# A change to a kernel

A Trainium2 kernel in Tile. Each change is traced through the code before it is run; then its result is given, and at the end why.

## The inputs

From the reference program:

~~~python
D_MODEL = 1024
BATCH = 1
SEQ = 2048
DEPTH = 1
CHUNK = 64
MEM_LEN = 256
FOX_HEADS = 8
FOX_HEAD_DIM = 64
FOX_WIDTH = FOX_HEADS * FOX_HEAD_DIM
POOL_WIDTH = D_MODEL - FOX_WIDTH
POOL_WINDOWS = (2, 4, 8, 16)
POOL_GROUPS = len(POOL_WINDOWS)
POOL_GROUP_DIM = POOL_WIDTH // POOL_GROUPS
IN_COLS = 3 * FOX_WIDTH + POOL_WIDTH + FOX_HEADS
MEM_HEADS = 4
MEM_HEAD_DIM = 128
MEM_WIDTH = MEM_HEADS * MEM_HEAD_DIM
D_FF = ((-(-8 * D_MODEL // 3) + 255) // 256) * 256
Q_BLOCK = 128
EPS = 1e-6
kernel_name = "fox_pool_hybrid_encoder"
_drawn_inputs = setup_inputs
def setup_inputs(seed: int = 0) -> dict:
    key = jax.random.key(seed)
    ks = jax.random.split(key, 24)
    f32 = jnp.float32
    D = D_MODEL
    def nrm(k, shape, fan_in):
        return jax.random.normal(k, shape, f32) * (fan_in ** -0.5)
    def gain(k, shape):
        return 1.0 + 0.05 * jax.random.normal(k, shape, f32)
    return {
        "x": jax.random.normal(ks[0], (BATCH, SEQ, D), f32),
        "mem": jax.random.normal(ks[1], (BATCH, MEM_LEN, D), f32),
        "g_mix": gain(ks[2], (DEPTH, D)),
        "w_in": nrm(ks[3], (DEPTH, D, IN_COLS), D),
        "b_forget": 3.0 + 0.5 * jax.random.normal(ks[4], (DEPTH, FOX_HEADS), f32),
        "g_q_fox": gain(ks[5], (DEPTH, FOX_HEAD_DIM)),
        "g_k_fox": gain(ks[6], (DEPTH, FOX_HEAD_DIM)),
        "w_pool": nrm(ks[7], (DEPTH, POOL_GROUPS, POOL_GROUP_DIM, POOL_GROUP_DIM), POOL_GROUP_DIM),
        "pool_scale": gain(ks[8], (DEPTH, POOL_WIDTH)),
        "w_out": nrm(ks[9], (DEPTH, D, D), D),
        "g_mem_q": gain(ks[10], (DEPTH, D)),
        "g_mem_kv": gain(ks[11], (DEPTH, D)),
        "w_mem_q": nrm(ks[12], (DEPTH, D, MEM_WIDTH), D),
        "w_mem_kv": nrm(ks[13], (DEPTH, D, 2 * MEM_WIDTH), D),
        "g_q_mem": gain(ks[14], (DEPTH, MEM_HEAD_DIM)),
        "g_k_mem": gain(ks[15], (DEPTH, MEM_HEAD_DIM)),
        "w_mem_out": nrm(ks[16], (DEPTH, MEM_WIDTH, D), MEM_WIDTH),
        "g_ffn": gain(ks[17], (DEPTH, D)),
        "w_gate_up": nrm(ks[18], (DEPTH, D, 2 * D_FF), D),
        "w_down": nrm(ks[19], (DEPTH, D_FF, D), D_FF),
    }
def setup_inputs(seed=0):
    import zlib
    import numpy as np
    out = dict(_drawn_inputs(seed))
    spreads = {}
    factors = {'g_q_fox': 6.075,
     'g_k_fox': 5.966,
     'g_mem_q': 8.0,
     'g_mem_kv': 8.0,
     'g_q_mem': 8.0,
     'g_k_mem': 8.0,
     'g_ffn': 8.0}
    for name, (base, spread) in spreads.items():
        noise = np.random.default_rng([zlib.crc32(name.encode()), seed]).standard_normal(out[name].shape)
        drawn = base * np.exp(spread * noise) if base else spread * noise
        out[name] = __import__('jax').numpy.asarray(drawn.astype(out[name].dtype))
    for name, factor in factors.items():
        out[name] = (out[name] * factor).astype(out[name].dtype)
    return out
~~~

## The kernel

This version passes the check below. Parts that the changes do not touch are left out, as marked.

~~~python
from contextlib import ExitStack
import concourse.bass as bass
import concourse.tile as tile
from concourse import mybir
from concourse.masks import make_identity
from concourse._compat import with_exitstack
F32 = mybir.dt.float32
F32R = mybir.dt.float32r
AF = mybir.ActivationFunctionType
ALU = mybir.AluOpType
AX = mybir.AxisListType
PSUM = bass.MemoryType.PSUM
DRAM = bass.MemoryType.DRAM
P = 128
S = 2048
D = 1024
KD = D // P
NT = S // P
# ... lines 19 to 25 left out
MW = MH * P
FF = 2816
NF = FF // P
# ... lines 29 to 33 left out
def block_kernel(ctx: ExitStack, tc: tile.TileContext, x, xT, memT, cols, rows, w_qkvf, w_p, w_pool, w_out,
                 w_mem_q, w_mem_kv, w_mem_out, w_gu, w_down, g_ffn_row, out):
    nc = tc.nc
    EN = mybir.EngineType
    in_order = lambda *more: tc.manual_schedule(engines={EN.PE, *more})
    act, dve, pool, pe, sp = nc.scalar, nc.vector, nc.gpsimd, nc.tensor, nc.sync
    def opened(stack, name, bufs=1, **kw):
# ... lines 41 to 43 left out
    def sub_hi(lo, src, hi, eng=None):
        (eng or dve).tensor_tensor(out=lo, in0=src, in1=f(hi), op=ALU.subtract)
    def mm3(ps, st, mv, first, last, goes_on=False):
        (sh, sl), (mh, ml) = st, mv
        pe.matmul(ps, lhsT=sh, rhs=mh, start=first, stop=False, skip_group_check=goes_on)
        pe.matmul(ps, lhsT=sh, rhs=ml, start=False, stop=False, skip_group_check=goes_on)
        pe.matmul(ps, lhsT=sl, rhs=mh, start=False, stop=last, skip_group_check=goes_on)
# ... lines 51 to 58 left out
    dr = opened(ctx, "dr", space=DRAM)
# ... lines 60 to 91 left out
    h2d = [dr.tile([P, D], F32, name=f"h2d{n}") for n in range(NT)]
    xTk = xT.rearrange("(k p) t -> p k t", p=P)
    B = 256
# ... lines 95 to 102 left out
    class Slots:
# ... lines 104 to 106 left out
        def take(self, dt):
            n = self.free.pop(0)
            return n, self.pl.tile(self.shape, dt, tag=f"{self.name}{n}", name=f"{self.name}{n}", bufs=1)
    xsl = Slots(xp, [P, 2, B], "xl", 9)
    xlow = []
    def x_load(b, src=xTk, qs=range(4)):
        while len(xlow) > 4:
            xsl.free.append(xlow.pop(0))
        tiles = []
# ... lines 116 to 120 left out
    def x_split(tiles, part=None, qs=range(4)):
        for q in qs:
# ... lines 123 to 125 left out
            if part is not None:
                sq = xp.tile([P, 2, B], F32, tag="xsq", name="xsq", bufs=2)[:] if q else part
                act.activation(sq, raw[:], AF.Square, scale=1.0 / 32.0)
                if q:
                    pool.tensor_tensor(out=part, in0=part, in1=sq, op=ALU.add)
            m, lo = xsl.take(F32R)
            sub_hi(lo[:], raw[:], hi[:])
            xsl.free.append(n)
            xlow.append(m)
            tiles[q] = hi, lo
    def x_part(tiles, k):
        return tuple(t_[:, k % 2] for t_ in tiles[k // 2])
    def x_parts(tiles):
        return tuple(zip(*(x_part(tiles, k) for k in range(KD))))
    def split_gain(hi, lo, raw, gain):
        act.activation(hi, raw, AF.Copy, scale=gain)
        dve.scalar_tensor_tensor(out=lo, in0=raw, scalar=gain, in1=f(hi), op0=ALU.mult, op1=ALU.subtract)
    def split(hi, lo, raw, gain=None, eng=None):
        if gain is None:
            act.copy(hi, raw)
            sub_hi(lo, raw, hi, eng)
        else:
            split_gain(hi, lo, raw, gain)
# ... lines 149 to 153 left out
    with ExitStack() as c0:
# ... lines 155 to 157 left out
        def token_sums(part):
            ssp = tpp.tile([P, 2], F32, tag="ss", name="ss", bufs=1)
            for j in range(2):
                for c in range(2):
                    pe.matmul(ssp[:, j:j + 1], lhsT=part[:, c, j * P:(j + 1) * P], rhs=ones[:, 0:1], start=c == 0,
# ... lines 163 to 170 left out
        first = in_order(EN.DVE, EN.Activation, EN.Pool, EN.SP)
        first.__enter__()
# ... lines 173 to 178 left out
        def load_kv(k):
            wk[k] = w_in_hi(k, F32)[:, :2 * MW]
            sp.dma_start(wk[k], w_mem_kv[k * P:(k + 1) * P, :])
        def split_kv(k):
            t_ = slab(k % 3, dt=F32R)
            hi, lo = t_[:, :2 * MW], t_[:, 2 * MW:]
            split(hi, lo, wk[k], g_mem_kv[:, k:k + 1])
            return hi, lo
        def load_w_in(k):
            n, raw = wsl.take(F32) if k < KD - 1 else (None, slab(3))
            w_raw[k] = n, raw[:, :QKVF]
            sp.dma_start(w_raw[k][1], w_qkvf[k * P:(k + 1) * P, :])
        def split_w_in(k):
            n, raw = w_raw[k]
            whi[k] = w_in_hi(k, F32R)
            wlo[k] = wsl.take(F32R)[1]
            split(whi[k][:], wlo[k][:], raw, g_mix[:, k:k + 1])
            wsl.free.append(n)
# ... lines 197 to 201 left out
        mpart = xp.tile([P, 2, B], F32, tag="part", name="part", bufs=1)
        mr = cst.tile([P, 2], F32, name="mr")
        for k in range(KD):
# ... lines 205 to 210 left out
            for m in range(2):
                ms_ = slice(m * P, (m + 1) * P)
                for a in range(2):
                    as_ = slice(a * MW, (a + 1) * MW)
                    mm3(kv[m][a][:], (mh[:, ms_], ml[:, ms_]), (wh[:, as_], wl[:, as_]), k == 0, k == KD - 1)
# ... lines 216 to 224 left out
            if k == 5:
                part = xp.tile([P, 2, B], F32, tag="part", name="part", bufs=1)
                x_split(xt, part[:])
# ... lines 228 to 232 left out
        mks, msk = ([zp.tile([P, MH, P], F32, tag="st", name="mks", bufs=4) for _ in range(2)] for _ in range(2))
# ... lines 234 to 236 left out
        for n in range(2, 4):
            sp.dma_start(mkvd[n], f(mkv[n]))
        kvs.close()
        def mem_key_norms():
            for m in range(2):
                act.activation(msk[m][:], mks[m][:], AF.Square)
                ms = zp.tile([P, MH], F32, tag="mkms", name="mkms", bufs=2)
                dve.tensor_reduce(out=ms[:], in_=msk[m][:], axis=AX.X, op=ALU.add)
# ... lines 245 to 248 left out
        def mem_keys():
            for m in range(2):
# ... lines 251 to 253 left out
                ms_ = slice(m * P, (m + 1) * P)
                split_gain(mkh[:, :, ms_], mkl[:, :, ms_], tp[:], gk_mem)
            for n in range(2):
                sp.dma_start(mkvd[n], f(mkv[n]))
        with ExitStack() as c1:
            zpp = opened(xstack, "zpp", space=PSUM)
            def project(i, j, hs, ls, ns, k_outer=False):
                zps = {n: zpp.tile([P, ZB], F32, tag="z", name="zps", bufs=4) for n in ns}
                ts = slice(j * P, (j + 1) * P)
                for k, n in ([(k, n) for k in range(KD) for n in ns] if k_outer else [(k, n) for n in ns for k in range(KD)]):
                    sl = slice(n * ZB, (n + 1) * ZB)
                    mm3(zps[n][:], (hs[k][:, ts], ls[k][:, ts]), (whi[k][:, sl], wlo[k][:, sl]), k == 0, k == KD - 1)
# ... lines 266 to 271 left out
            ssp = token_sums(part)
# ... lines 273 to 277 left out
            def normed_heads(i, z):
# ... lines 279 to 283 left out
                sp.dma_start(vd[:, :, i, :].rearrange("h p c -> p h c"), vq[:, :1024].rearrange("p (h c) -> p h c", h=H))
                dve.tensor_tensor(out=fl[:, :, i], in0=z[:, 1536:1544], in1=bfor, op=ALU.add)
# ... lines 286 to 289 left out
                dve.tensor_reduce(out=ms[:], in_=qf, axis=AX.X, op=ALU.add)
# ... lines 291 to 304 left out
            def to_heads(i, zr, qs):
                for q in qs:
# ... lines 307 to 312 left out
                    sp.dma_start(qkT[q][:, :, i * P:(i + 1) * P].rearrange("h p t -> p h t"), st[:])
            wp = opened(lstack, "wp")
            def project_p(hs, ls, zs, ks):
                per = NG // len(zs)
                for k, g in ([(k, g) for k in ks for g in range(NG)] if per == 1 else
                             [(k, g) for g in range(NG) for k in ks]):
                    mm3(zs[g // per][:, g % per], (wph[k][:, g * P:(g + 1) * P], wpl[k][:, g * P:(g + 1) * P]),
                        (hs[k], ls[k]), k == 0, k == KD - 1)
            def load_w_p(pl, k):
# ... lines 322 to 324 left out
                sp.dma_start(w_raw[k], w_p[k * P:(k + 1) * P, :])
            def split_w_p(k):
                split(wph[k][:], wpl[k][:], w_raw[k], g_mix[:, k:k + 1])
# ... lines 328 to 330 left out
            for b in range(NB):
                hs, ls = x_parts(xt)
                for j in range(2):
# ... lines 334 to 340 left out
                    else:
# ... lines 342 to 346 left out
                        if j == 0:
                            ssp = token_sums(part)
                        zps.update(project(i, j, hs, ls, range(1, 4)))
# ... lines 350 to 356 left out
                    if j == 0:
                        if b + 1 < NB:
                            part = xp.tile([P, 2, B], F32, tag="part", name="part", bufs=1)
                            x_split(xt, part[:])
# ... lines 361 to 365 left out
            zs = [zpp.tile([P, 2, B], F32, tag="z", name="zp", bufs=4) for _ in range(NG)]
            to_heads(NT - 2, zr, (3,))
# ... lines 368 to 377 left out
            to_heads(NT - 1, zr, range(4))
            first.__exit__(None, None, None)
    cdr = cd[:].rearrange("(h i) t -> h (i t)", h=H)
    def load_values(h):
        v = hp.tile([P, NT, P], F32R, tag="v", name="v", bufs=2)
        sp.dma_start(f(v[:]), vd[h])
        return v
    def load_head(h, pl, queue=sp):
# ... lines 386 to 393 left out
    with xstack:
        wq_ = opened(xstack, "wo_pool", side="right")
        pt = opened(xstack, "pt", side="right")
        def load_split(pl, src, name, eng=None):
            hi = pl.tile([P, 512], F32R, name=name + "h")
            lo = pl.tile([P, 512], F32R, name=name + "l")
            raw = zp.tile([P, 4, P], F32, tag="st", name="wr", bufs=4)
            sp.dma_start(raw[:] if len(src.shape) == 3 else raw[:].rearrange("p a c -> p (a c)"), src)
            split(hi[:], lo[:], raw[:].rearrange("p a c -> p (a c)"), eng=eng)
            return hi, lo
# ... lines 404 to 415 left out
        def windows(b, zs, rb, prev):
            pT = pt.tile([P, NG, HIS + B], F32, tag="pT", name="pT", bufs=2)
            if prev is None:
                pool.memset(pT[:, :, :HIS], 0.0)
            else:
                dve.tensor_copy(pT[:, :, :HIS], prev[:, :, B:B + HIS])
            per = NG // len(zs)
            for i, z in enumerate(zs):
# ... lines 424 to 427 left out
            for st in range(NG):
# ... lines 429 to 431 left out
                dve.tensor_tensor(out=nx[:, st:, lead:], in0=cur[:, st:, lead:],
                                   in1=cur[:, st:, lead - sh:HIS + B - sh], op=ALU.add)
                dve.scalar_tensor_tensor(out=mixed[:, st], in0=nx[:, st, HIS:], scalar=1.0 / (2 * sh),
                                         in1=pT[:, st, HIS:], op0=ALU.mult, op1=ALU.subtract)
                if b == 0:
                    dve.tensor_tensor(out=mixed[:, st, :HIS], in0=nx[:, st, HIS:2 * HIS], in1=pinv[:, st],
                                      op=ALU.mult)
                    dve.tensor_tensor(out=mixed[:, st, :HIS], in0=mixed[:, st, :HIS], in1=pT[:, st, HIS:2 * HIS],
                                      op=ALU.subtract)
# ... lines 441 to 446 left out
        def pooled(mxh, mxl):
            poh = pt.tile([P, NG, B], F32R, tag="poh", name="poh")
            pol = pt.tile([P, NG, B], F32R, tag="pol", name="pol")
            for i in range(2):
                op = zpp.tile([P, 2, B], F32, tag="z", name="op", bufs=4)
                for j in range(2):
                    g = 2 * i + j
                    mm3(op[:, j], (wph2[:, g], wpl2[:, g]), (mxh[:, g], mxl[:, g]), True, True)
# ... lines 455 to 458 left out
        def out_pool(b, poh, pol):
            for j in range(2):
                i = 2 * b + j
                ts = slice(j * P, (j + 1) * P)
                xr = pt.tile([P, D], F32, tag="xr", name="xr", bufs=4)
                sp.dma_start(xr[:], x[i * P:(i + 1) * P, :])
                for a in range(2):
                    ps = tpp.tile([P, 512], F32, tag="tp", name="oo", bufs=3)
                    for g in range(NG):
                        mm3(ps[:], (poh[:, g, ts], pol[:, g, ts]), (wop[g, a][0][:], wop[g, a][1][:]),
                            g == 0, g == NG - 1)
                    as_ = slice(a * 512, (a + 1) * 512)
                    dve.tensor_tensor(out=xr[:, as_], in0=ps[:], in1=xr[:, as_], op=ALU.add)
                pool.dma_start(h1d[i][:], xr[:])
        def cumulated():
            HN = H * NT
# ... lines 475 to 480 left out
            dve.scalar_tensor_tensor(out=e[:], in0=mn[:], scalar=2.0, in1=flv, op0=ALU.mult, op1=ALU.subtract)
            act.activation(e[:], e[:], AF.Exp)
            act.activation(e[:], e[:], AF.Ln, bias=ones[:, 0:1], scale=1.0)
            dve.tensor_tensor(out=e[:], in0=mn[:], in1=e[:], op=ALU.subtract)
            tots = pt.tile([P, H, NT], F32, name="tots")
            car = pt.tile([P, H, NT], F32, name="car")
# ... lines 487 to 490 left out
            for i in range(1, NT):
                pool.tensor_tensor(out=car[:, :, i:i + 1], in0=car[:, :, i - 1:i], in1=tots[:, :, i - 1:i], op=ALU.add)
            yield
            loc = tpp.tile([P, HN], F32, tag="ss", name="loc", bufs=1)
            pe.matmul(loc[:], lhsT=utri[:], rhs=e[:], start=True, stop=True)
            dve.tensor_tensor(out=e[:], in0=loc[:], in1=car[:].rearrange("p h i -> p (h i)"), op=ALU.add)
            yield
# ... lines 498 to 500 left out
            sp.dma_start(cd[:], mn[:])
            yield
        with in_order():
            prev, mxs, pos, cum = None, {}, {}, cumulated()
            for n in range(NB + 2):
                if n < NB:
# ... lines 507 to 509 left out
                    else:
                        zs = [zpp.tile([P, 2, B], F32, tag="z", name="zp", bufs=4) for _ in range(2)]
# ... lines 512 to 523 left out
                    if 1 <= n <= 3:
                        next(cum)
                    prev, *mxs[n] = windows(n, zs, rb, prev)
                if n == 5:
                    head0 = load_head(0, hpa)
                if n == NB:
                    lstack.close()
                    hp = opened(hps, "hp")
                    v0 = load_values(0)
                if n - 2 >= 0:
                    out_pool(n - 2, *pos.pop(n - 2))
                if 0 <= n - 1 < NB:
                    pos[n - 1] = pooled(*mxs.pop(n - 1))
# ... lines 537 to 545 left out
    def load_cat(i):
        c = hp.tile([P, NT, P], F32R, tag="v", name="v", bufs=2)
        cats[i] = c[:, :NG], c[:, NG:2 * NG], f(c[:, 2 * NG:3 * NG])
        sp.dma_start(cats[i][2], catT[i // 4][:, i % 4 * P:(i % 4 + 1) * P].rearrange("(k p) t -> p k t", p=P))
    def split_cat(i):
        hi, lo, raw = cats[i]
        dve.tensor_copy(hi, raw)
        sub_hi(lo, raw, hi)
    with ExitStack() as c0:
# ... lines 555 to 560 left out
        def later(n, fn):
            due.append([n, fn])
# ... lines 563 to 568 left out
        def score_items(unit):
# ... lines 570 to 574 left out
            for q in range(4):
# ... lines 576 to 578 left out
                unit["rows"].append(s)
                cm = hp.tile([P, 512], F32, tag="cm", name="cm", bufs=3)
                w_ = (q + 1) * P
                pool.affine_select(out=cm[:, :w_], in_=cb[:, 512 * b:512 * b + w_], pattern=[[-1, w_]],
                                   compare_op=ALU.is_ge, fill=BIG, base=q * P, channel_multiplier=1)
                mx = tpool.tile([P, 5], F32, tag="mx", name="mx", bufs=8)
                for c in range(b + 1):
                    w = min(512, n - 512 * c)
                    wn = max(256, w)
                    cs = slice(512 * c, 512 * c + w)
                    ps = sps.tile([P, 512], F32, tag="s", name="sps", bufs=3)
                    for a, kk in enumerate((kh, kl)):
                        pe.matmul(ps[:, :wn], lhsT=qs[:, i * P:(i + 1) * P], rhs=kk[:, 512 * c:512 * c + wn],
                                  start=(a == 0), stop=(a == 1))
                    dve.tensor_tensor_reduce(out=s[:, cs], in0=ps[:, :w], in1=(cm[:, :w] if c == b else cb[:, cs]),
                                             scale=1.0, scalar=BIG, op0=ALU.add, op1=ALU.min, accum_out=mx[:, c:c + 1])
                    if c == b:
                        ng = mx[:, 4:5] if b else mx[:, 0:1]
                        if b:
                            later(3, lambda mx=mx, ng=ng: dve.tensor_reduce(out=ng, in_=mx[:, :b + 1], axis=AX.X,
                                                                             op=ALU.min))
                        def expo(s=s, l=l, q=q, ng=ng, n=n, g=0):
                            w2 = min(1024, n - 1024 * g)
                            sl = slice(1024 * g, 1024 * g + w2)
# ... lines 603 to 606 left out
                    yield True
            later(EX + X2 + INV, lambda: inverse(unit))
        def inverse(unit):
# ... lines 610 to 612 left out
            pool.tensor_tensor(out=li[:], in0=l[:, :, 0], in1=l[:, :, 1], op=ALU.add)
            dve.reciprocal(li[:], li[:])
            sp.dma_start(ld[4 * h + b].rearrange("q t -> t q"), li[:])
            later(BACK, lambda: inverse_back(unit))
        def inverse_back(unit):
            h, b = unit["u"]
            unit["lb"] = lbs = tpool.tile([DH, 512], F32, tag="lbs", name="lbs", bufs=3)
            sp.dma_start(lbs[:], ld[4 * h + b].rearrange("q t -> (q t)").partition_broadcast(DH))
        def finish(unit, acc):
# ... lines 622 to 624 left out
            dve.tensor_tensor(out=fo[:], in0=acc[:DH, :], in1=fo[:], op=ALU.add)
# ... lines 626 to 631 left out
        def value_items(unit):
# ... lines 633 to 637 left out
            state = dict(n=0)
# ... lines 639 to 643 left out
            def step(flush=False):
# ... lines 645 to 649 left out
            for j in range(nk):
# ... lines 651 to 660 left out
                sl = slice(q0 * P, 512)
# ... lines 662 to 672 left out
                wait.append([lag, (j, qa, ph, pl)])
                step()
                yield True
            def drain():
                step(True)
# ... lines 678 to 680 left out
        units = [dict(u=(h, b)) for h in range(H) for b in range(NT // 4)]
# ... lines 682 to 685 left out
        def load_w_of():
            parts = halves(hpa)
            for n, (hi, lo) in enumerate(parts):
                wof[n // 2, n % 2] = hi, lo
                def load(n=n, hi=hi, lo=lo):
                    g, a = n // 2, n % 2
                    raw = spool.tile([P, 512], F32, tag="s0", name="wofr", bufs=4)
                    sp.dma_start(raw[:], w_out[g * P:(g + 1) * P, a * 512:(a + 1) * 512])
                    later(14, lambda: split(hi, lo, raw[:], eng=pool))
                later(4 + 4 * n, load)
        def load_w_q():
            parts = halves(hpb)
            for c in range(4):
                raw = spool.tile([P, 1024], F32, tag="s1", name="wqr", bufs=4)
                sp.dma_start(raw[:].rearrange("p (k c) -> p k c", k=2),
                             w_mem_q[c * 2 * P:(c + 1) * 2 * P, :].rearrange("(k p) c -> p k c", p=P))
                for n in range(2 * c, 2 * c + 2):
                    wq[n] = hi, lo = parts[n]
                    job = lambda hi=hi, lo=lo, n=n, v=raw[:, n % 2 * 512:(n % 2 + 1) * 512]: \
                          split(hi, lo, v, g_mem_q[:, n:n + 1])
                    if n < 2:
                        later(8 + 2 * n, job)
                    else:
                        rest.append(job)
        def all_scores():
            for un in units:
# ... lines 712 to 717 left out
                yield from score_items(un)
# ... lines 719 to 721 left out
        def all_values():
            for un in units:
                yield from value_items(un)
        with in_order(EN.DVE, EN.Activation):
            sg, vg = all_scores(), all_values()
            lead, more = 0, True
            while True:
                if more and lead < LEAD:
                    n = next(sg, None)
                    more = n is not None
                    lead += more
                else:
                    n = next(vg, None)
                    if n is None:
                        break
                    lead -= 1
                tick()
            while due:
                tick()
    def turn(bank, src, n, hi, lo, gain=None):
        for q in range(0, n, 4):
            tp = bank()
            for e_ in range(4):
                pe.transpose(tp[:, e_], src[:, q + e_], ident[:])
            if gain is None:
                act.copy(hi(q), tp[:])
                sub_hi(lo(q), tp[:], hi(q))
            else:
                act.activation(hi(q), tp[:], AF.Copy, scale=gain)
                dve.scalar_tensor_tensor(out=lo(q), in0=tp[:], scalar=gain, in1=f(hi(q)), op0=ALU.mult,
                                         op1=ALU.subtract)
    FT = 512
# ... lines 754 to 759 stand in the diff
        n = SLABS.index(op)
        hi, lo = (slab(2 * (n % 2) + c, (hpa, hpb)[n // 2], F32R) for c in range(2))
        ops[op] = [(hi[:, j * FT:(j + 1) * FT], lo[:, j * FT:(j + 1) * FT]) for j in range(4)]
    def token_ops(ps_, j, raw, sums, names, eng=dve):
        x = dict(zip(("x11", "x12", "x21", "x22"), raw))
        for n, nm in enumerate(("x11", "x12", "x21", "x22")):
            sp.dma_start(x[nm], hTd[2 * ps_ + n // 2][j + 4 * (n % 2)])
        tt = lambda o, p_, q_, op, e_=dve: e_.tensor_tensor(out=o, in0=p_, in1=q_, op=op)
        put = lambda nm, v: split(*ops[nm][j], v) if nm in names else None
        put("x11", x["x11"])
        put("x12", x["x12"])
        s1, s2 = sums
        tt(s1, x["x21"], x["x22"], ALU.add)
        tt(s2, s1, x["x11"], ALU.subtract)
        put("s2", s2)
        put("s1", s1)
        put("x22", x["x22"])
        tt(x["x21"], x["x11"], x["x21"], ALU.subtract, eng)
        tt(x["x12"], x["x12"], s2, ALU.subtract, eng)
        for nm, v in (("s3", x["x21"]), ("s4", x["x12"])):
            if nm in names:
                put(nm, v)
            else:
                pool.dma_start(late_d[nm][j][:], v)
    LATE = 4
    def turn_normed(i, q, hn, tp):
        for e_ in range(4):
            pe.transpose(tp[:, e_], hn[:, e_ * P:(e_ + 1) * P], ident[:])
        st = hp.tile([P, 4, P], F32, tag="cm", name="hst", bufs=3)
        dve.tensor_tensor(out=st[:], in0=tp[:], in1=gffn[:, q:q + 4].unsqueeze(2).to_broadcast([P, 4, P]), op=ALU.mult)
        pool.dma_start(hTd[i // 4][q:q + 4, :, i % 4 * P:(i % 4 + 1) * P].rearrange("k p t -> p k t"), st[:])
    def raw_in_v(j):
        v = hp.tile([P, 4, FT], F32, tag="v", name="xraw", bufs=2)
        return [v[:, n] for n in range(4)], [hp.tile([P, FT], F32, tag="cm", name="xsum", bufs=3)[:] for _ in range(2)]
    with ExitStack() as c0:
# ... lines 795 to 799 left out
        def h1t(i):
            h1 = tk.tile([P, D], F32, tag="h1", name="h1", bufs=6)
            sp.dma_start(h1[:], h1d[i][:])
            return h1
        h1s = {}
        def load_tile(i):
            h1s[i] = h1t(i)
            for c in (i, i + 1):
                if c < NT and c not in cats:
                    load_cat(c)
                    split_cat(c)
        def out_fox(i, a):
            h1, (hi, lo, _) = h1s[i], cats[i]
            ps = bigp.tile([P, 512], F32, tag="mm", name="mmps", bufs=2)
            for g in range(NG):
                mm3(ps[:], (hi[:, g], lo[:, g]), wof[g, a], g == 0, g == NG - 1)
            as_ = slice(a * 512, (a + 1) * 512)
            dve.tensor_tensor(out=h1[:, as_], in0=ps[:], in1=h1[:, as_], op=ALU.add)
        def transposed(src, n, hi, lo, gain=None):
            turn(lambda: bigp.tile([P, 4, P], F32, tag="tp", name="tp2", bufs=2), src, n, hi, lo, gain)
# ... lines 820 to 830 left out
        def query_norm(r, hTh, hTl):
            ps = bigp.tile([P, 512], F32, tag="mm", name="mmps", bufs=2)
            for k in range(KD):
                mm3(ps[:], (hTh[:, k], hTl[:, k]), wq[k], k == 0, k == KD - 1)
            mq = hp.tile([P, MH, P], F32, tag="cm", name="mq", bufs=3)
            act.activation(mq[:].rearrange("p h d -> p (h d)"), ps[:], AF.Copy, scale=r[:])
            sq = hp.tile([P, MH, P], F32, tag="cm", name="mqsq", bufs=3)
            act.activation(sq[:], mq[:], AF.Square)
            ms4 = tk.tile([P, MH], F32, tag="ms4", name="ms4", bufs=2)
            dve.tensor_reduce(out=ms4[:], in_=sq[:], axis=AX.X, op=ALU.add)
# ... lines 841 to 849 left out
        def softmax(mqh, mql):
            sc = bigp.tile([P, MH, MEM], F32, tag="sc", name="scps", bufs=1)
            for h in range(MH):
                mm3(sc[:, h], (mqh[:, h], mql[:, h]), (mkh[:, h], mkl[:, h]), True, True)
            ng = tk.tile([P, MH], F32, tag="ng4", name="ng4", bufs=2)
            dve.tensor_reduce(out=ng[:], in_=sc[:], axis=AX.X, op=ALU.max, negate=True)
# ... lines 856 to 862 left out
        def weights_tm(pm, pTh, pTl, j):
            ts = slice(j * P, (j + 1) * P)
            transposed(pm[:].rearrange("p h (m t) -> p (h m) t", m=2), 2 * MH,
                       lambda q: pTh[:].rearrange("p h m t -> p (h m) t")[:, q:q + 4, ts],
                       lambda q: pTl[:].rearrange("p h m t -> p (h m) t")[:, q:q + 4, ts])
        def mem_values(pTh, pTl):
            moh = tk.tile([P, MH, B], F32R, tag="moh", name="moh", bufs=1)
            mol = tk.tile([P, MH, B], F32R, tag="mol", name="mol", bufs=1)
            for h2 in range(2):
                mo = bigp.tile([P, 2, B], F32, tag="mo", name="mops", bufs=2)
                for e_ in range(2):
                    h = 2 * h2 + e_
                    hs_ = slice(h * P, (h + 1) * P)
                    for m in range(2):
                        mm3(mo[:, e_], (mvh[:, m, hs_], mvl[:, m, hs_]), (pTh[:, h, m], pTl[:, h, m]), m == 0, m == 1)
# ... lines 878 to 880 left out
        def mem_out(i, h1, mo, a):
            ts = slice((i % 2) * P, (i % 2 + 1) * P)
            as_ = slice(a * 512, (a + 1) * 512)
            ps = bigp.tile([P, 512], F32, tag="mm", name="mmps", bufs=2)
            for k in range(MH):
                mm3(ps[:], (mo[0][:, k, ts], mo[1][:, k, ts]), (wm[k, a][0][:], wm[k, a][1][:]),
                    k == 0, k == MH - 1)
            dve.tensor_tensor(out=h1[:, as_], in0=ps[:], in1=h1[:, as_], op=ALU.add)
            if a == 1:
                pool.dma_start(h2d[i][:], h1[:])
                if i >= NT - LATE:
# ... lines 892 to 900 left out
        def ffn_turn(i):
            hn = hns.pop(i)
            for q in range(0, KD, 4):
                turn_normed(i, q, hn[:, q * P:(q + 4) * P], bigp.tile([P, 4, P], F32, tag="tp", name="tp2", bufs=2))
        with in_order(EN.SP):
            qd, mqd, qtd, pmd, pts, mod = {}, {}, {}, {}, {}, {}
            for n in range(2):
# ... lines 908 to 910 left out
                if n == 0:
                    for job in rest:
                        job()
# ... lines 914 to 918 left out
            for n in range(NT + 1):
                if n < NT:
                    mqd[n] = query_norm(*qd.pop(n))
                if n - 5 in hns and n < NT:
# ... lines 923 to 925 left out
                if i < NT and i not in h1s:
# ... lines 927 to 930 left out
                if n < 2:
                    for e_ in range(2 * n, 2 * n + 2):
                        sp.dma_start(f(mkv[e_][:]), mkvd[e_])
                elif n < 4:
                    for h in range(2 * n - 4, 2 * n - 2):
                        for a in range(2):
                            wm[h, a] = hi, lo = [w4.tile([P, 512], F32R, name=f"wm{h}{a}{c}") for c in "hl"]
                            raw = hp.tile([P, 512], F32, tag="cm", name="wmr", bufs=3)
                            sp.dma_start(raw[:], w_mem_out[h * P:(h + 1) * P, a * 512:(a + 1) * 512])
                            split(hi[:], lo[:], raw[:])
                i = n - 3
                if i % 2 == 1 and 0 <= i < NT:
                    mod[i // 2] = mem_values(*pts.pop(i // 2))
                i = n - 1
                if 0 <= i < NT:
                    pmd[i] = softmax(*qtd.pop(i))
                i = n - 2
                if 0 <= i < NT:
                    if i % 2 == 0:
                        pts[i // 2] = [tk.tile([P, MH, 2, B], F32R, tag=t, name=t, bufs=1) for t in ("pTh", "pTl")]
                    weights_tm(pmd.pop(i), *pts[i // 2], i % 2)
                i = n - 4
                if ahead:
                    out_fox(n + 2, 0)
                elif i < NT:
                    mem_out(i, h1s[i], mod[i // 2], 0)
                if n + 1 < NT:
                    qd[n + 1] = query(h1s[n + 1])
                if ahead:
                    out_fox(n + 2, 1)
                elif i < NT:
                    mem_out(i, h1s.pop(i), mod[i // 2], 1)
                if n < NT:
                    qtd[n] = query_t(mqd.pop(n))
                if n == NT - 1:
                    for op in SLABS:
                        slab_op(op)
                for j in range(max(0, 2 * (n - NT + 1)), 2 * (n - NT + 2)):
                    token_ops(0, j, *raw_in_v(j), SLABS, pool)
            out_mem = lambda i, a: mem_out(i, h1s[i], mod[i // 2], a)
            out_mem(NT - 3, 0)
            weights_tm(pmd.pop(NT - 1), *pts[NT // 2 - 1], 1)
            out_mem(NT - 3, 1)
            ffn_turn(NT - 5)
            mod[NT // 2 - 1] = mem_values(*pts.pop(NT // 2 - 1))
            for i in range(NT - 2, NT):
                for a in range(2):
                    out_mem(i, a)
# ... lines 979 to 997 stand in the diff
            for a, hv in enumerate(halves):
                sp.dma_start(hv, h2d[i][:, a * FT:(a + 1) * FT])
                act.activation(bank(6 + a), hv, AF.Square, scale=1.0 / 32.0, accum_out=ms[:, a:a + 1])
            pool.tensor_tensor(out=ms[:, 0:1], in0=ms[:, 0:1], in1=ms[:, 1:2], op=ALU.add)
            r = fb.tile([P, 1], F32, tag="fr", name="fr", bufs=2)
            rsqrt(r[:], ms[:, 0:1])
            for hv in halves:
                act.activation(hv, hv, AF.Copy, scale=r[:])
            def turns_():
                for a, hv in enumerate(halves):
# ... lines 1008 to 1014 stand in the diff
            sp.dma_start(raw[:], w_gu[t].rearrange("p (k a c) -> p k a c", k=KD, a=2))
            b = {(kh, a): raw[:, 4 * kh:4 * kh + 4, a] for kh in range(2) for a in range(2)}
            quad = lambda v: v.rearrange("p (k c) -> p k c", k=4)
            sum_ = lambda n: quad(hp.tile([P, FT], F32, tag="cm", name=n, bufs=3)[:])
            w = {}
            def put(nm, v):
                w[nm] = hi, lo = word(), word()
                split(quad(hi), quad(lo), v)
            sub = lambda o, p_, q_: dve.tensor_tensor(out=o, in0=p_, in1=q_, op=ALU.subtract)
            put("b11", b[0, 0])
            put("b21", b[1, 0])
            t1 = sum_("t1")
            sub(t1, b[0, 1], b[0, 0])
            t2 = sum_("t2")
            sub(t2, b[1, 1], t1)
            put("t2", t2)
# ... lines 1031 to 1076 stand in the diff
                    act.copy(cur["s2"], a)
                    product(b, w["t1"], "s1", True)
                    product(a, w["t3"], "s3", False)
                    cur["s3"] = temp("s3")
# ... lines 1081 to 1136 stand in the diff
    col = lambda v, n: v.reshape(n, P).T
    pinv = np.zeros((NG, 16), np.float32)
    for g in range(NG):
        w = 2 << g
        pinv[g] = np.float32(1.0) / np.minimum(np.arange(16) + 1, w).astype(np.float32)
    w_in = a["w_in"][0]
    gu = a["w_gate_up"][0].reshape(KD, P, 2, NF, P)
    wd = a["w_down"][0]
    cols = [col(a["g_mix"][0], 8), col(a["g_mem_q"][0], 8), col(a["g_mem_kv"][0], 8),
            col(a["pool_scale"][0], 4), col(a["g_q_mem"][0], 1), col(a["g_k_mem"][0], 1), np.zeros((P, 2), np.float32)]
    rows = [a["g_q_fox"][0], a["g_k_fox"][0], a["b_forget"][0], pinv.reshape(-1)]
    arr = {
        "x": a["x"][0], "xT": a["x"][0].T, "memT": a["mem"][0].T,
        "cols": np.concatenate(cols, axis=1), "rows": np.concatenate(rows),
        "w_qkvf": np.concatenate([w_in[:, :3 * FOXW], w_in[:, 3 * FOXW + POOLW:]], axis=1),
        "w_p": w_in[:, 3 * FOXW:3 * FOXW + POOLW],
        "w_pool": a["w_pool"][0], "w_out": a["w_out"][0], "w_mem_q": a["w_mem_q"][0],
        "w_mem_kv": a["w_mem_kv"][0], "w_mem_out": a["w_mem_out"][0],
        "w_gu": gu.transpose(3, 1, 0, 2, 4).reshape(NF, P, KD * 2 * P),
        "w_down": wd.reshape(FF, 2, 512).transpose(1, 0, 2),
        "g_ffn_row": a["g_ffn"][0],
    }
    return {k: np.ascontiguousarray(v) for k, v in arr.items()}
def kernel(**inputs):
    import concourse.bacc as _bacc
    from concourse.bass_utils import run_bass_kernel_spmd as _run
    nc = _bacc.Bacc("TRN2", target_bir_lowering=False, num_devices=1)
    arrays, args = {}, []
    for name, a in _laid_out(inputs).items():
        arrays[f"in_{name}_dram"] = a
        args.append(nc.dram_tensor(f"in_{name}_dram", a.shape, mybir.dt.from_np(a.dtype), kind="ExternalInput").ap())
    args.append(nc.dram_tensor("out_0_dram", (S, D), F32, kind="ExternalOutput").ap())
# ... lines 1169 to 1172 left out
~~~

## The check

Each version is built for the chip and then run in the instruction-level simulator with its race detector on. The run must end, and the outputs must be finite and agree with the reference within bounds. A version can fail by a data race, a semaphore race, a deadlock, NaN or inf, wrong values, a read of memory that it has not written, or a refusal by the build. The simulator fills memory that was never written with NaN and refuses most reads of bytes that still belong to an earlier tile. Tile gives a tile its slot at its first write; tiles of one tag take their slots in the order in which the code first writes them, while other ready work may be reordered; a deadlock over slots is found when the kernel is built. The race detector takes semaphore waits and drains, with what follows from them, as order. Queue order serves between TensorE's matmuls and transposes, except in the row-tile case below; on another engine it does not order a compute instruction's write after an earlier compute instruction's read, whatever the distance. It also counts as data races, when nothing orders them, two engines on one PSUM bank and 32-partition quadrant, reads included; two matmuls from different row tiles of one tiling mode into one bank and quadrant; and two Pool instructions in which different Q7 cores both read or both write the same 16 partitions, the cores being counted from each operand's start partition. A wait on an engine's compute instruction covers its earlier compute instructions. Most reads of SBUF or PSUM bytes last written under another tensor's name are refused, padding included.

## Change 1, to the kernel above

~~~diff
--- before.py
+++ after.py
@@ -754,6 +754,10 @@
     hTd = [dr.tile([KD, P, FT], F32, name=f"hTd{n}") for n in range(S // FT)]
     actd = [[dr.tile([P, FT], F32, name=f"act{t}b{n}") for n in range(S // FT)] for t in range(NF)]
     SLABS = ("x11", "x12", "s2", "s1")
+    NK = NF // 2
+    wsum = [{f"t{n}": dr.tile([P, FT], F32, name=f"wt{n}k{k}") for n in range(1, 5)} for k in range(NK)]
+    act_sum = [[{f"s{n}": dr.tile([P, FT], F32, name=f"as{n}k{k}p{p_}") for n in range(1, 5)} for k in range(NK)]
+               for p_ in range(2)]
     late_d = {op: [dr.tile([P, FT], F32, name=f"{op}d{j}") for j in range(4)] for op in ("s3", "s4")}
     ops = {}
     def slab_op(op):
@@ -979,19 +983,22 @@
     with hps, ExitStack() as c0:
         fb = opened(c0, "ffb")
         fps = opened(c0, "fps", space=PSUM)
-        word = lambda: fb.tile([P, FT], F32R, tag="w", name="fw", bufs=28)[:]
-        temp = lambda n: fb.tile([P, FT], F32, tag="t", name=n, bufs=7)[:]
+        word = lambda: fb.tile([P, FT], F32R, tag="w", name="fw", bufs=16)[:]
+        temp = lambda n: fb.tile([P, FT], F32, tag="t", name=n, bufs=14)[:]
         bank = lambda n: fps.tile([P, FT], F32, tag=f"bk{n}", name=f"bk{n}", bufs=1)[:]
         OPS = ("x11", "x12", "s2", "s1", "s3", "s4", "x22")
         def late_ops():
             for op in OPS[4:]:
                 ops[op] = [tuple(fb.tile([P, FT], F32R, tag=f"{op}{c}{j}", name=f"{op}{c}{j}", bufs=1)[:]
                                  for c in "hl") for j in range(4)]
+        def load_late(op):
+            late_raw[op] = [temp("xr") for _ in range(4)]
+            for j in range(4):
+                sp.dma_start(late_raw[op][j], hTd[1][j + 4] if op == "x22" else late_d[op][j][:])
         def put_late(op):
             for j in range(4):
-                raw = temp("xr")
-                sp.dma_start(raw, hTd[1][j + 4] if op == "x22" else late_d[op][j][:])
-                split(*ops[op][j], raw)
+                split(*ops[op][j], late_raw[op][j])
+        late_raw = {}
         def late_tile(i):
             halves = [temp("h2") for _ in range(2)]
             ms = fb.tile([P, 2], F32, tag="fms", name="fms", bufs=2)
@@ -1008,7 +1015,8 @@
                     turn_normed(i, 4 * a, hv, bank(6 + a).rearrange("p (k t) -> p k t", k=4))
             return turns_
         def raw_in_t(j):
-            return [temp("xr") for _ in range(4)], [hp.tile([P, FT], F32, tag="cm", name="xsum", bufs=3)[:]
+            raw = fb.tile([P, 4, FT], F32, tag="wd", name="xraw", bufs=1)
+            return [raw[:, n] for n in range(4)], [hp.tile([P, FT], F32, tag="cm", name="xsum", bufs=3)[:]
                                                     for _ in range(2)]
         def weight_ops(t):
             raw = hp.tile([P, KD, 2, P], F32, tag="v", name="graw", bufs=2)
@@ -1031,46 +1039,79 @@
             put("t1", t1)
             sub(b[0, 1], b[1, 1], b[0, 1])
             put("t3", b[0, 1])
-            put("b22", b[1, 1])
             t4 = sum_("t4")
             sub(t4, b[1, 0], t2)
             put("t4", t4)
+            put("b22", b[1, 1])
             return w
+        def down_sums(k):
+            raw = fb.tile([P, 4, FT], F32, tag="wd", name="wdr", bufs=1)
+            for c in range(2):
+                sp.dma_start(raw[:, 2 * c:2 * c + 2],
+                             w_down[:, (2 * k + c) * P:(2 * k + c + 1) * P, :].rearrange("a p c -> p a c"))
+            b11, b12, b21, b22 = (raw[:, n] for n in range(4))
+            sub = lambda o, p_, q_: pool.tensor_tensor(out=o, in0=p_, in1=q_, op=ALU.subtract)
+            t3 = temp("t3")
+            sub(t3, b22, b12)
+            sub(b12, b12, b11)
+            sub(b22, b22, b12)
+            sub(b21, b21, b22)
+            for nm, v in (("t3", t3), ("t1", b12), ("t2", b22), ("t4", b21)):
+                pool.dma_start(wsum[k][nm][:], v)
+        def act_sums(ps_, k, blocks, names):
+            to = lambda nm: act_sum[ps_][k][nm]
+            for nm in names:
+                p_, q_, op = dict(s3=("a11", "a21", ALU.subtract), s1=("a21", "a22", ALU.add),
+                                  s2=("s1", "a11", ALU.subtract), s4=("a12", "s2", ALU.subtract))[nm]
+                blocks[nm] = temp(nm)
+                pool.tensor_tensor(out=blocks[nm], in0=blocks[p_], in1=blocks[q_], op=op)
+                pool.dma_start(to(nm)[:], blocks[nm])
         def product(ps, wop, xop, first):
             for j in range(4):
                 cs = slice(j * P, (j + 1) * P)
                 mm3(ps, (wop[0][:, cs], wop[1][:, cs]), ops_now[xop][j], first and j == 0, j == 3, not first)
-        def gate_up(ps_, between):
+        def gate_up(ps_, between, follow, turned=0):
             prev = None
+            blocks = {}
             for t in range(NF + 1):
                 cur = None
                 if t < NF:
-                    if (t, 0) in between:
-                        between[t, 0]()
+                    for job in between.get((t, 0), ()):
+                        job()
                     w = weight_ops(t)
-                    if (t, 1) in between:
-                        between[t, 1]()
-                    a, b, c = (bank(3 * (t % 2) + n) for n in range(3))
+                    for job in between.get((t, 1), ()):
+                        job()
+                    a, b, c = (bank(3 * ((t + turned) % 2) + n) for n in range(3))
                     cur = dict(t=t, w=w, a=a, b=b)
                     product(a, w["b11"], "x11", True)
                     s1 = temp("s1")
                     act.copy(s1, a)
+                else:
+                    next(follow)
                 if prev:
+                    k, odd = divmod(prev["t"], 2)
                     product(prev["a"], prev["w"]["t4"], "x22", False)
                     g1 = temp("g1")
                     act.activation(g1, prev["a"], AF.Silu)
                     dve.tensor_tensor(out=prev["s3"], in0=prev["s3"], in1=g1, op=ALU.mult)
+                    blocks["a22" if odd else "a21"] = prev["s3"]
                     pool.dma_start(actd[prev["t"]][2 * ps_ + 1][:], prev["s3"])
+                    if odd:
+                        act_sums(ps_, k, blocks, ("s1", "s2"))
                 if cur:
                     product(c, w["b21"], "x12", True)
                     dve.tensor_tensor(out=s1, in0=c, in1=s1, op=ALU.add)
                     act.activation(s1, s1, AF.Silu)
                     cur["s1"] = s1
+                else:
+                    next(follow)
                 if prev:
                     product(prev["b"], prev["w"]["b22"], "s4", False)
                     dve.tensor_tensor(out=prev["s2"], in0=prev["b"], in1=prev["s2"], op=ALU.add)
                     dve.tensor_tensor(out=prev["s2"], in0=prev["s2"], in1=prev["s1"], op=ALU.mult)
+                    blocks["a12" if odd else "a11"] = prev["s2"]
                     pool.dma_start(actd[prev["t"]][2 * ps_][:], prev["s2"])
+                    act_sums(ps_, k, blocks, ("s4",) if odd else ("s3",))
                 if cur:
                     product(a, w["t2"], "s2", False)
                     cur["s2"] = temp("s2")
@@ -1081,56 +1122,90 @@
                     act.copy(cur["s3"], a)
                     dve.tensor_tensor(out=cur["s3"], in0=b, in1=cur["s3"], op=ALU.add)
                 prev = cur
-        def down(n, between):
-            ps = [bank(m) for m in range(8)]
-            ws, os_ = {}, {}
-            def part(t, j, a):
-                xh, xl, w = ws[t]
-                ts = slice(j * P, (j + 1) * P)
-                mm3(ps[2 * j + a], (xh[:, ts], xl[:, ts]), w[a], t == 0, t == NF - 1)
-            for t in range(NF):
-                if t in between:
-                    between[t]()
-                raw = hp.tile([P, 4, FT], F32, tag="v", name="draw", bufs=2)
-                sp.dma_start(raw[:, :2], w_down[:, t * P:(t + 1) * P, :].rearrange("a p c -> p a c"))
-                sp.dma_start(raw[:, 2], actd[t][n][:])
-                tiles = [(word(), word()) for _ in range(3)]
-                for (hi, lo), m in zip(tiles, (2, 0, 1)):
-                    split(hi, lo, raw[:, m])
-                ws[t] = (*tiles[0], tiles[1:])
-                if t < NF - TAIL:
-                    for j in range(4):
-                        for a in range(2):
-                            part(t, j, a)
-            for j in range(4):
-                i = 4 * n + j
-                for a in range(2):
-                    as_ = slice(a * 512, (a + 1) * 512)
+        def down(ps_, between):
+            X, Y = (0, 1, 2, 6), (3, 4, 5, 7)
+            wd = lambda a, odd: lambda k: w_down[a, (2 * k + odd) * P:(2 * k + odd + 1) * P, :]
+            ad = lambda half, odd: lambda k: actd[2 * k + odd][2 * ps_ + half][:]
+            ws = lambda nm: lambda k: wsum[k][nm][:]
+            as_ = lambda nm: lambda k: act_sum[ps_][k][nm][:]
+            products = ((ad(0, 0), wd(0, 0), X, True, "11"), (ad(0, 1), wd(0, 1), Y, True, "11"),
+                        (as_("s2"), ws("t2"), X, False, "12"), (as_("s1"), ws("t1"), Y, True, "22"),
+                        (as_("s3"), ws("t3"), X, False, "22"), (as_("s4"), wd(1, 1), Y, False, "12"),
+                        (ad(1, 1), ws("t4"), X, False, "21"))
+            outs = {}
+            step, raw = 0, None
+            for n, (xs, wsrc, banks, begins, to) in enumerate(products):
+                ps = [bank(m) for m in banks] if begins else held[banks]
+                if begins:
+                    held = {**(held if n else {}), banks: ps}
+                last = n == len(products) - 1
+                place = lambda j: (slice((4 * (2 * ps_ + int(to[0]) - 1) + j) * P, (4 * (2 * ps_ + int(to[0]) - 1) + j + 1) * P),
+                                   slice((int(to[1]) - 1) * FT, int(to[1]) * FT))
+                def part(j, k, x, w):
+                    mm3(ps[j], (x[0][:, j * P:(j + 1) * P], x[1][:, j * P:(j + 1) * P]), w,
+                        begins and k == 0, k == NK - 1, not begins)
+                def residual(j):
                     o = temp("o")
-                    sp.dma_start(o, h2d[i][:, as_])
-                    for t in range(NF - TAIL, NF):
-                        part(t, j, a)
-                    dve.tensor_tensor(out=o, in0=ps[2 * j + a], in1=o, op=ALU.add)
-                    pool.dma_start(out[i * P:(i + 1) * P, as_], o)
+                    rows_, cs = place(j)
+                    sp.dma_start(o, h2d[rows_.start // P][:, cs])
+                    return o
+                def take(j, fresh):
+                    o = outs[to][j]
+                    dve.tensor_tensor(out=o, in0=ps[j], in1=o, op=ALU.add)
+                    if not fresh or to == "21":
+                        rows_, cs = place(j)
+                        pool.dma_start(out[rows_, cs], o)
+                fresh = to not in outs
+                kept = {}
+                for k in range(NK):
+                    for job in between.get(step, ()):
+                        job()
+                    if step % 2 == 0:
+                        raw = hp.tile([P, 4, FT], F32, tag="v", name="draw", bufs=2)
+                    m = 2 * (step % 2)
+                    x, w = (word(), word()), (word(), word())
+                    sp.dma_start(raw[:, m], xs(k))
+                    sp.dma_start(raw[:, m + 1], wsrc(k))
+                    split(*x, raw[:, m])
+                    split(*w, raw[:, m + 1])
+                    if fresh and k == NK - 3:
+                        outs[to] = [residual(j) for j in range(4)]
+                    if last and k >= NK - TAIL:
+                        kept[k] = x, w
+                    else:
+                        for j in range(4):
+                            part(j, k, x, w)
+                    step += 1
+                    if not last or k < NK - 1:
+                        yield
+                for j in range(4):
+                    for k, (x, w) in kept.items():
+                        part(j, k, x, w)
+                    take(j, fresh)
+            yield
         TAIL = 3
         with in_order(EN.SP):
             late_ops()
             turns = {}
-            first = {(0, 1): lambda: (put_late("s3"), put_late("x22")), (1, 1): lambda: put_late("s4")}
+            early = {(0, 1): [lambda: [load_late(op) for op in ("s3", "x22", "s4")], lambda: put_late("s3"),
+                               lambda: put_late("x22")], (1, 1): [lambda: put_late("s4")]}
             for n in range(LATE):
-                first[4 + 2 * n, 1] = lambda n=n: turns.update({n: late_tile(NT - LATE + n)})
-                first[5 + 2 * n, 1] = lambda n=n: turns.pop(n)()
+                early[4 + 2 * n, 1] = [lambda n=n: turns.update({n: late_tile(NT - LATE + n)})]
+                early[5 + 2 * n, 1] = [lambda n=n: turns.pop(n)()]
+            for k in range(NK):
+                early.setdefault((2 * k + 1, 0), []).append(lambda k=k: down_sums(k))
+            def next_ops(j):
+                if j == 0:
+                    for op in SLABS:
+                        slab_op(op)
+                    late_ops()
+                token_ops(1, j, *raw_in_t(j), OPS)
             for ps_ in range(2):
                 ops_now = dict(ops)
-                gate_up(ps_, first if ps_ == 0 else {})
-                def next_ops(j):
-                    if j == 0:
-                        for op in SLABS:
-                            slab_op(op)
-                        late_ops()
-                    token_ops(1, j, *raw_in_t(j), OPS)
-                down(2 * ps_, {})
-                down(2 * ps_ + 1, {3 + 4 * j: (lambda j=j: next_ops(j)) for j in range(4)} if ps_ == 0 else {})
+                after = down(ps_, {20 + 14 * j: [lambda j=j: next_ops(j)] for j in range(4)} if ps_ == 0 else {})
+                gate_up(ps_, early if ps_ == 0 else {}, after, ps_)
+                for _ in after:
+                    pass
 def _laid_out(inp):
     import numpy as np
     a = {k: np.asarray(v) for k, v in inp.items()}
~~~

### Trace

1. The diff, hunk by hunk.
 - DRAM tiles: adds `NK = 11`, `wsum` (T1..T4 per k) and `act_sum` (S1..S4 per pass and k).
 - Pool sizes: tag `w` goes from 28 to 16 slots and tag `t` from 7 to 14, each slot [128, 512] fp32 (2 KiB). `load_late` is split from `put_late`.
 - `raw_in_t` takes tag `wd`, one slot of 8 KiB.
 - `weight_ops` puts t4 before b22. `down_sums` and `act_sums` are new Pool work.
 - `gate_up` gains `follow` and `turned`. Its banks become `3 * ((t + turned) % 2) + n`, and two `next(follow)` calls run at t = NF.
 - `down` becomes a generator of seven products on X = (0,1,2,6) and Y = (3,4,5,7), bank tags with `bufs=1`.
 - The driver passes `turned = ps_`.

2. Space. Tags w, t and wd give 32 + 28 + 8 = 68 KiB, against 56 + 14 = 70 KiB before. The sum shrinks.

3. Weight sums. `raw[:, 2c:2c+2]` holds K tile 2k+c with both column halves, so the names b11, b12, b21, b22 fit. T3 = b22-b12, T1 = b12-b11, T2 = b22-T1, and the last is b21-T2 = -T4. All operands are SBUF, which is legal for Pool.

4. Activation sums. Odd t closes with a22, then s1 = a21+a22 and s2 = s1-a11. Then a12 gives s4 = a12-s2, and even t gives s3 = a11-a21. Each name is set before its read: a21 and a11 at even prev, a22 and then a12 at odd prev. Each block is written under its own temp.

5. Down algebra.
 - X = P1, Y = P2: output 11 is their sum.
 - X += S2·T2 goes to 12, and a fresh Y = S1·T1 goes to 22.
 - X += S3·T3 completes 22.
 - Y += S4·B22 completes 12.
 - X += A22·(-T4) gives 21.
 These are the right combinations. `place` gives row tile 4(2ps_+r)+j and column half c. The values are right if it runs.

6. Accumulation flags. A product that continues passes `begins and k == 0` = False for start, so it adds where has_written is set. The opening start=True covered the whole 2 KiB bank, and by the Trainium skill's PSUM page only TensorE changes the bits, so DVE's read in `take` between products leaves them set. This holds provided no other tile enters the bank meanwhile.

7. Temps. `load_late` takes 12 of 14 before any s1 exists. By put_late("s4") at (1,1), eight are released after their splits. In down the live outs peak at "12" and "22", 8 slots, with "21" taken after both are sent. 14 suffices.

8. Words. Could 16 be short? At t the previous t4 and b22 still hold 4, leaving 12 for the first six operands in put order. The seventh, b22, waits only for the current b11 product, which on PE comes before the previous t4 product. ACT and DVE are not in the manual order here (`in_order(EN.SP)`), so other ready work passes the waiting split. Four words per down step fit alongside. No cycle shows.

9. Banks at the hand-over, pass 0 (`turned` = 0). t = 20 has 20 % 2 = 0, banks 0,1,2. t = 21 has banks 3,4,5. At t = 22 `cur` is None, and the first `next(follow)` enters `down(0, ...)` at n = 0, k = 0. It creates bank(0), bank(1), bank(2), bank(6) and issues `part(j, 0, x, w)`. Old tiles of bk0..bk2 belong to t = 20, whose last product was issued at t = 21. Bank 6 was last used by the late tiles' turns at t = 5 + 2·3 = 11. Then `product(prev["a"], ...)` goes on in bank 3. The sets are disjoint and this hand-over is clean.

10. Leaving pass 0. The last product is on X. gate_up(1) has t = 0 with `(0 + 1) % 2` = 1, banks 3,4,5, whose last read was the sixth product's `take`. t = 1 takes banks 0,1,2 after the seventh product's `take`. Every old access precedes in program order.

11. Banks at the hand-over, pass 1 (`turned` = 1). t = 21 has (21 + 1) % 2 = 0, so a, b, c = bank(0), bank(1), bank(2). Does down(1) still start on X? Yes: `X, Y = (0, 1, 2, 6), (3, 4, 5, 7)` does not depend on ps_, and products[0] uses X. At t = 22 the PE stream as issued is:
 - `next(follow)`: 12 matmuls of product 1, k = 0, the first into a new tile of tag bk0;
 - `product(prev["a"], prev["w"]["t4"], "x22", False)` into the old bk0 tile;
 - `next(follow)` again: k = 1;
 - `product(prev["b"], prev["w"]["b22"], "s4", False)` into the old bk1 tile.

12. Can the new bk0 tile get its slot? bk0 has `bufs=1`. The old tile is released only after all its accessors: the t4 product, the Silu reading `prev["a"]`, and so on. That product stands after the new tile's first write on PE. Might the scheduler swap them? The block runs under `in_order(EN.SP)`, which is `manual_schedule(engines={EN.PE, SP})`, so PE keeps code order. The new matmul waits for the slot, the slot for the old tile's t4 product, and that product for the new matmul ahead of it. This is a closed cycle, and bk1 repeats it with `prev["b"]`.

13. Other places, briefly. `next_ops` at steps 20, 34, 48, 62 uses wd after the last `down_sums` (t = 21). The slabs it rewrites had their last reads in gate_up(0). Nothing there fails sooner.

14. Weighing. Algebra, space, temps and words hold, and pass 0's hand-over is clean. Pass 1's hand-over asks for bk0 while its only slot must still serve a later matmul on an engine held in order. This is certain on every schedule and arises before any simulation. The forecast is a slot deadlock found when the kernel is built.

Verdict before the run: it deadlocks (chance of passing: 4 in 100).

### Result

The version deadlocked.

~~~text
DeadlockException: Deadlock detected!
Tile draw_24196 (needed by I-24201, InstDMACopy from kernel.py::1167) is waiting for a slot of tag 'v' of pool 'hp' (bufs=2); all of that tag's slots are held by draw_24106, draw_24151.
Tile bk0_24017 (needed by I-24032, InstMatmult from kernel.py::48) is waiting for a slot of tag 'bk0' (without tag= or offset=, a tile's tag is its name) of pool 'fps' (bufs=1); all of that tag's slots are held by bk0_23911.
Tile fw_24129 (needed by I-24135, InstTensorCopy from kernel.py::145) is waiting for a slot of tag 'w' of pool 'ffb' (bufs=16); all of that tag's slots are held by fw_23903, fw_23904, fw_23907, fw_23908, fw_24022, fw_24023, fw_24024, fw_24025, fw_24066, fw_24067, fw_24068, fw_24069, fw_24107, fw_24108, fw_24109, fw_24110.
If the tiles on a line above must be live at the same time, raise bufs= for their tag or give some of them another tag.
  line 1244, in kernel: with tile.TileContext(nc) as tc:
~~~

## Trying a fix

Step 12 found it: bk0_24017 is the first tile of `down(1, ...)`, and bk0_23911 is t = 21's `a`. The 16 'w' slots (4 for t4 and b22, 12 for down steps 0 to 2) and both 'v' slots are stuck behind it. The start set must follow `turned`.

~~~diff
--- before.py
+++ after.py
@@ -1124,5 +1124,5 @@
                 prev = cur
         def down(ps_, between):
-            X, Y = (0, 1, 2, 6), (3, 4, 5, 7)
+            X, Y = ((0, 1, 2, 6), (3, 4, 5, 7))[::-1 if ps_ else 1]
             wd = lambda a, odd: lambda k: w_down[a, (2 * k + odd) * P:(2 * k + odd + 1) * P, :]
             ad = lambda half, odd: lambda k: actd[2 * k + odd][2 * ps_ + half][:]
~~~

In pass 1, X becomes (3, 4, 5, 7), whose last gate_up user is t = 20, closed at t = 21; t = 21 keeps 0, 1, 2 until Y begins eleven steps later. Pass 0 and its exit stay as they were. Temp and word counts do not change, and the last product's kept words are 12 of 16. The remaining risk is a wrong value or race that no run has reached yet. Chance of passing: 82 in 100.

The patched version passed the check.

The run confirms that opening pass 1 on banks 3, 4, 5, 7 removes the slot cycle, and that nothing else fails the check in the simulator; the patched version was not run on a chip. The patch cures the fault for the check. It gives up nothing: `turned` and the interleaving of `down` with the last trip of `gate_up` stay. No other printed place needs mending.

## Why change 1 failed

The rule that decides is that a tile of a `bufs=1` tag gets its slot only after the last access of the tile before it. If that access comes later in an order kept on one engine, the two wait for each other. It follows from `bank` and from `in_order(EN.SP)`, which keeps PE in code order.

Before the change `down` was called after `gate_up` had issued its whole loop, the trip t = NF included. Every old bank tile then had its last product ahead of the first down matmul.

On a chip. The build stops while the instructions are being ordered, so no program exists and nothing reaches a chip.

The trace in hindsight. Steps 11 and 12 decided it. The recounts hold: 68 against 70 KiB, 12 matmuls per `next(follow)`, a peak of 8 live outs. The message names only `bk0`; the `bk1` repeat in step 12 is not shown by the run. Step 7's "14 suffices" counts the late loads and the outs, not the temps of `gate_up` and `act_sums`; the patched version, with the same 14, settles it. Step 8's doubt about 16 words is settled likewise: `w` fills here, but the patched version keeps the same 16.

To carry over. When a generator's work is interleaved into another loop's last trip, list for each pass the tags, in PSUM or SBUF, whose slots are all held by tiles that the loop still has to access. Check that no new tile of such a tag is first written ahead of the access that must free its slot, in an order kept on one engine. Repeat the count for every parity offset such as `turned`.
